# A change to a kernel

A Trainium2 kernel in Tile for eight cores. Each change is traced through the code before it is run; then its result is given, and at the end why.

## The inputs

From the reference program:

~~~python
D_MODEL = 1024
BATCH = 1
SEQ = 512
DEPTH = 2
GRID_W = 64
CTX_LEN = 256
HEAD_DIM = 64
NA_HEADS = 6
NA_WIN_R = 8
NA_WIN_C = 16
SG_GROUPS = 4
SG_CHUNK = 128
GQA_Q_HEADS = 6
GQA_KV_HEADS = 2
Q_BLOCK = 128
ROPE_THETA = 10000.0
D_A = NA_HEADS * HEAD_DIM
D_B = SG_GROUPS * HEAD_DIM
D_C = GQA_Q_HEADS * HEAD_DIM
D_MIX = D_A + D_B + D_C
D_KV_C = GQA_KV_HEADS * HEAD_DIM
IN_SIZES = (D_A, D_A, D_A, 2 * D_B, D_C, D_KV_C, D_KV_C)
D_IN = 3 * D_A + 2 * D_B + D_C + 2 * D_KV_C
D_FF = int(math.ceil(8 * D_MODEL / 3 / 256)) * 256
N_MOD = 6
ALPHA = (2 * DEPTH) ** 0.25
BETA = (8 * DEPTH) ** -0.25
LN_EPS = 1e-6
kernel_name = "hybrid_na_sgmlp_gqa_deepnorm_prefix"
_drawn_inputs = setup_float32
def setup_float32(seed: int = 0) -> dict:
    key = jax.random.key(0)
    ks = jax.random.split(key, 24)
    n = jax.random.normal
    f = jnp.float32
    return {
        "x": n(ks[0], (BATCH, SEQ, D_MODEL), f),
        "c": n(ks[1], (BATCH, D_MODEL), f),
        "ctx": n(ks[2], (BATCH, CTX_LEN, D_MODEL), f),
        "c_ctx": n(ks[3], (D_MODEL,), f),
        "w_mod": n(ks[4], (DEPTH, D_MODEL, N_MOD * D_MODEL), f) * (0.5 * D_MODEL ** -0.5),
        "b_mod": n(ks[5], (DEPTH, N_MOD * D_MODEL), f) * 0.02,
        "w_in": n(ks[6], (DEPTH, D_MODEL, D_IN), f) * D_MODEL ** -0.5,
        "rpb": n(ks[7], (DEPTH, NA_HEADS, 2 * NA_WIN_R - 1, 2 * NA_WIN_C - 1), f) * 0.02,
        "w_s": n(ks[8], (DEPTH, SG_GROUPS, SG_CHUNK, SG_CHUNK), f) * SG_CHUNK ** -0.5,
        "b_s": n(ks[9], (DEPTH, SG_GROUPS, SG_CHUNK), f) * 0.02,
        "g_sgu": 1.0 + 0.02 * n(ks[10], (DEPTH, D_B), f),
        "g_q": 1.0 + 0.02 * n(ks[11], (DEPTH, HEAD_DIM), f),
        "g_k": 1.0 + 0.02 * n(ks[12], (DEPTH, HEAD_DIM), f),
        "g_out": 1.0 + 0.02 * n(ks[13], (DEPTH, D_MIX), f),
        "w_o": n(ks[14], (DEPTH, D_MIX, D_MODEL), f) * (D_MIX ** -0.5 * BETA),
        "ln1_g": 1.0 + 0.02 * n(ks[15], (DEPTH, D_MODEL), f),
        "ln1_b": 0.02 * n(ks[16], (DEPTH, D_MODEL), f),
        "w_ffn_in": n(ks[17], (DEPTH, D_MODEL, 2 * D_FF), f) * D_MODEL ** -0.5,
        "w_ffn_out": n(ks[18], (DEPTH, D_FF, D_MODEL), f) * (D_FF ** -0.5 * BETA),
        "ln2_g": 1.0 + 0.02 * n(ks[19], (DEPTH, D_MODEL), f),
        "ln2_b": 0.02 * n(ks[20], (DEPTH, D_MODEL), f),
    }
def setup_float32(seed=0):
    import zlib
    import numpy as np
    out = dict(_drawn_inputs(seed))
    spreads = {}
    factors = {'b_mod': 3.26, 'rpb': 8.0, 'b_s': 8.0, 'g_sgu': 8.0, 'g_q': 8.0, 'g_k': 8.0, 'g_out': 8.0}
    for name, (base, spread) in spreads.items():
        noise = np.random.default_rng([zlib.crc32(name.encode()), seed]).standard_normal(out[name].shape)
        drawn = base * np.exp(spread * noise) if base else spread * noise
        out[name] = jnp.asarray(drawn.astype(out[name].dtype))
    for name, factor in factors.items():
        out[name] = (out[name] * factor).astype(out[name].dtype)
    return out
def setup_inputs():
    return {k: jnp.asarray(v).astype(jnp.bfloat16) for k, v in setup_float32(0).items()}
~~~

## The kernel

This version passes the check below. Parts that the changes do not touch are left out, as marked.

~~~python
import contextlib
import numpy as np
import concourse.bass as bass
from concourse import mybir
BF = mybir.dt.bfloat16
H = mybir.dt.float16
F32 = mybir.dt.float32
ALU = mybir.AluOpType
ACT = mybir.ActivationFunctionType
AX = mybir.AxisListType
G8 = [list(range(8))]
EPS = 1e-6
# ... lines 13 to 25 left out
def const_tables():
# ... lines 27 to 41 left out
    C = np.zeros((8, 96, 2, 2, 16), np.float32)
    S = np.zeros((8, 96, 2, 2, 16), np.float32)
    C[:, 64:] = 1.0
    C[:, :64, :, 0] = C[:, :64, :, 1] = cos.reshape(8, 64, 2, 16)
    S[:, :64, :, 0] = -sin.reshape(8, 64, 2, 16)
    S[:, :64, :, 1] = sin.reshape(8, 64, 2, 16)
    CS = np.stack([C.reshape(8, 96, 64), S.reshape(8, 96, 64)], 2)
    return J, mask, np.ascontiguousarray(CS)
def kernel(tc, ins, outs):
# ... lines 51 to 53 left out
    V, A, P, D = nc.vector, nc.scalar, nc.gpsimd, nc.sync
# ... lines 55 to 62 left out
    with (
        tc.sbuf_pool(name="cst", bufs=1) as cst,
        tc.sbuf_pool(name="wts", bufs=1) as wts,
        tc.sbuf_pool(name="act", bufs=1) as act,
        tc.sbuf_pool(name="wk", bufs=1) as wk,
        tc.psum_pool(name="psS", bufs=2) as psS,
        tc.psum_pool(name="psB", bufs=4) as psB,
        contextlib.ExitStack() as stack,
        contextlib.ExitStack() as stack2,
    ):
        def bank2(name):
            return psS.tile([128, 2, 512], F32, tag="S", name=name)
        def bank1(name, dt=F32):
            return psB.tile([128, 512 if dt == F32 else 1024], dt, tag="B", name=name)
        stack.enter_context(tc.manual_schedule(engines={mybir.EngineType.PE, mybir.EngineType.SP}))
        def gather(parts, stream=None):
            trig = []
            with tc.collective(replica_groups=G8, shared_outs=[p[0] for p in parts], sems=len(parts),
                               stream=stream) as cc:
                incs = []
                for (dst, src, pat), sem in zip(parts, cc.sems):
                    if pat is None:
                        incs.append(cc.remote_dma_broadcast_einops(dst, src, remote_sem=sem,
                                                                   rearrange="R P S F -> S P R F"))
                    else:
                        incs.append(cc.remote_dma_broadcast_einops(dst, src, remote_sem=sem, repeat=pat))
                    trig.append(cc.last_trigger)
# ... lines 90 to 92 left out
        def after(dma, trig):
            tc.add_manual_dep(dma.ins, trig.ins.name, SYNC, reason="weights stream behind the exchange")
# ... lines 95 to 98 left out
        xtok = act.tile([96, 1024], BF, name="xtok", tag="big", bufs=5)
        D.dma_start(out=xtok[0:64, :], in_=ins["x"][0])
        P.dma_start(out=xtok[64:96, :], in_=ins["ctx"][0])
# ... lines 102 to 104 left out
        def load_wm(l, j):
            t = wts.tile([128, 8, 256], BF, name=f"wm{l}{j}", tag="wm", bufs=2)
# ... lines 107 to 112 left out
        def load_brow(l):
            ds = []
            for j in range(3):
                lj = l * 3 + j
                dst = brow[0][:] if lj == 0 else brow[1][2 * lj - 2:2 * lj, :]
                if lj:
                    ds.append(D.dma_start(out=dst, in_=ins["b_mod"][l, bass.ds(pid * 256 + j * 2048, 256)].rearrange(
# ... lines 120 to 138 left out
        load_rr(0, P, nc.gpsimd.partition_id())
# ... lines 140 to 160 left out
        def warm(bank, n):
            for _ in range(2 * n):
                mm(bank[:, 0:256], lhsT=ident[:], rhs=wz[:], start=True, stop=True)
        th = wk.tile([16, 2, 128], F32, tag="fa", bufs=2, name="th")
# ... lines 165 to 173 left out
        pt = bank1("pt", H)
# ... lines 175 to 178 left out
        def bias_cols(i):
            n = (2, 10)[i]
            pb = bank1(f"pb{i}", BF)
# ... lines 182 to 200 left out
        def mod_blocks(name, blocks, defer=False):
            nb = len(blocks)
            ps = bank1(f"pm{name}")
# ... lines 204 to 210 left out
            for bi, (l, j) in enumerate(blocks):
                c0 = l * 6 + j * 2
                ready = V.tensor_tensor(snd[:, bi * 2:bi * 2 + 2, :], pv[:, bi * 2:bi * 2 + 2, :],
                                bcol[:, c0:c0 + 2].unsqueeze(2).to_broadcast([128, 2, 2]), op=ALU.add)
            rcv = cst.tile([128, 8, nb * 4], F32, name=f"mr{name}")
            tr = gather([(rcv[:], snd[:].rearrange("p a v -> p (a v)"), "R p f -> S p R f")])
            late = lambda: mod_cols(blocks, rcv)
            if defer:
                return (tr, late, ready)
            late()
            return tr
# ... lines 222 to 227 left out
        for d_ in [late_k] + load_win(0, [(768, 1152), (0, 384)]):
            after(d_, ready_a)
        p2 = (pid % 2) * 64
        p4 = (pid % 4) * 32
        def load_small(l):
            ds = []
            ds.append(D.dma_start(out=wsr[0:64, l], in_=ins["w_s"][l, :, bass.ds(p2, 64), :].rearrange("g p q -> p g q")))
            ds.append(D.dma_start(out=wsr[64:96, l],
                                  in_=ins["w_s"][l, :, bass.ds(p4, 32), :].rearrange("g p q -> p g q")))
            with nc.allow_non_contiguous_dma(reason="small bias load"):
                ds.append(D.dma_start(out=bsr[0:64, l], in_=ins["b_s"][l, :, bass.ds(p2, 64)].rearrange("g p -> p g")))
                ds.append(D.dma_start(out=bsr[64:96, l], in_=ins["b_s"][l, :, bass.ds(p4, 32)].rearrange("g p -> p g")))
# ... lines 240 to 243 left out
        def ln_gen(u, n, name, box, bank=None, tg=""):
            sq = wk.tile([128, 8, n], BF, tag=f"sq{n}{tg}", name=f"sq{name}")
            V.tensor_tensor(sq[:], u, u, op=ALU.mult)
            yield
            st = bank(f"st{name}")[:, 0] if bank else bank1(f"st{name}")
# ... lines 249 to 251 left out
            for k in range(8):
                mm(sv[:, 1, :], lhsT=ones[:], rhs=sq[:, k], start=(k == 0), stop=(k == 7))
# ... lines 254 to 266 left out
            box.append(d[:])
# ... lines 268 to 275 left out
        def expand(key, col):
            t = cst.tile([128, 8, 32], H, name=f"ex{key}".replace("(", "").replace(")", "").replace(", ", "_").replace("'", ""),
                         tag=f"ex{key[0]}{key[2]}")
            P.tensor_copy(t[:], col.unsqueeze(2).to_broadcast([128, 8, 32]))
# ... lines 280 to 296 left out
        def step(g):
            return next(g, StopIteration) is not StopIteration
        def fast(g):
            with tc.high_priority():
                return step(g)
        def drain(*gs):
            for g in gs:
                while fast(g):
                    pass
        biasb, wsx, wsc = [], [], []
        def bias_setup(l):
            pr_ = bank1(f"prr{l}", BF)
# ... lines 309 to 313 left out
            biasb.append(bb)
            pbks = []
            for q in range(2):
# ... lines 317 to 321 left out
                pbks.append(pbk)
                yield
            for q, pbk in enumerate(pbks):
                for b in range(2):
                    c0 = q * 32 + b * 16
                    V.tensor_tensor(
                        bb[:].rearrange("p a i c -> p (a i) c")[:, :, c0:c0 + 16],
                        pbk[:, b, 0:384].rearrange("p (c a) -> p a c", a=24),
                        maskt[:, c0:c0 + 16].unsqueeze(1).to_broadcast([128, 24, 16]), op=ALU.add)
                yield
        h = act.tile([128, 8, 96], H, tag="h", bufs=2, name="h0")
        A.activation(bag[:, 2:3], bag[:, 1:2], ACT.Ln, bias=epsc[0:96])
        A.activation(bag[:, 3:4], bag[:, 2:3], ACT.Exp, scale=-0.5)
        xh0 = act.tile([96, 1024], H, tag="big", bufs=5, name="xh0")
        V.tensor_scalar(xh0[:], xtok[:], bag[:, 0:1], bag[:, 3:4], op0=ALU.subtract, op1=ALU.mult)
        pxh = bank1("pxh", H)
        warm(bank1("pwm"), 1)
        for k in range(8):
            tp(pxh[:, k * 96:(k + 1) * 96], xh0[:, k * 128:(k + 1) * 128], identh[0:96, 0:96])
        px = bank1("px", BF)
        for k in range(8):
            tp(px[:, k * 96:(k + 1) * 96], xtok[:, k * 128:(k + 1) * 128], ident[0:96, 0:96])
        xT = act.tile([128, 8, 96], H, tag="xT", bufs=2, name="xT0")
        xhT = wk.tile([128, 8, 96], H, tag="rB", bufs=2, name="xhT0")
        V.tensor_copy(xhT[:].rearrange("p k t -> p (k t)"), pxh[:, 0:768])
        cols_a()
        m0 = modg[0, 0]
        ks = 6
        for k in range(ks, 8):
            for v, (a, b) in enumerate(((0, 64), (64, 96))):
                A.activation(h[:, k, a:b], xhT[:, k, a:b], ACT.Identity, bias=m0[:, 0, v, k:k + 1], scale=m0[:, 1, v, k:k + 1])
        for half, op in ((1, ALU.mult), (0, ALU.add)):
            for v, (a, b) in enumerate(((0, 64), (64, 96))):
                V.tensor_tensor(h[:, 0:ks, a:b], (xhT if half else h)[:, 0:ks, a:b],
                                m0[:, half, v, 0:ks].unsqueeze(2).to_broadcast([128, ks, b - a]), op=op)
        A.copy(xT[:].rearrange("p k t -> p (k t)"), px[:, 0:768])
        ropeC, ropeS = [], []
        def rope_tables(l, e):
            rc = cst.tile([96, 8, 64], F32, name=f"rc{l}")
            rsn = cst.tile([96, 8, 64], F32, name=f"rsn{l}")
            ropeC.append(rc)
            ropeS.append(rsn)
            for i, (a, b) in ((1, (6, 8)), (0, (0, 6))):
                g8 = cst.tile([96, 2, 64], F32, name=f"g8{l}{i}", tag="g8", bufs=2)
                e.tensor_scalar(g8[:, 0, :], gqk[:, i, l, :], 1.0 if i else 0.125, None, op0=ALU.mult)
                gv4 = g8[:].rearrange("p w (a s f) -> p w a s f", a=2, s=2)
                for s in range(2):
                    e.tensor_copy(gv4[:, 1, :, s, :], gv4[:, 0, :, 1 - s, :])
                for t, w in ((rc, 0), (rsn, 1)):
                    e.tensor_tensor(t[:, a:b, :], CSt[:, w, :].unsqueeze(1).to_broadcast([96, b - a, 64]),
                                    g8[:, w, :].unsqueeze(1).to_broadcast([96, b - a, 64]), op=ALU.mult)
                yield
        tabs0 = rope_tables(0, V)
        step(tabs0)
        bdx = act.tile([128, 6, 128], H, name="bdx")
        bdc = act.tile([128, 3, 2, 64], H, name="bdc")
        P.memset(bdx[:], 0.0)
        P.memset(bdc[:], 0.0)
        pc = [act.tile([128, 8, 96], H, name=f"pc{i}") for i in range(3)]
        for t in pc:
            P.memset(t[:], 0.0)
        gk, gvt, z2s, sh = {}, {}, {}, {}
        def drain_ret(g):
            while True:
                try:
                    next(g)
                except StopIteration as e:
                    return e.value
        def project_kv(*a):
            return drain_ret(kv_gen(*a))
        def kv_gen(l, p0, p1, name, gate=None, nw=0):
            w = win[l]
            n = p1 - p0
            pr_ = slice(p0, p1)
            if l not in gk:
                gk[l] = act.tile([128, 8, 4, 96], H, name=f"gk{l}", tag="gk")
                gvt[l] = act.tile([96, 8, 776], H, name=f"gv{l}", tag="gv")
            hh = h[:, :, p0:p1]
            tpos = dict(tile_position=(0, 64)) if p0 else {}
            pkv = bank1(f"pkv{name}")
            warm(pkv, nw)
            for k in range(8):
                mm(pkv[pr_, 0:256], lhsT=hh[:, k, :], rhs=w[:, k, 2048:2304], start=(k == 0), stop=(k == 7), **tpos)
            if p0 == 0:
                sh[l] = (wk.tile([96, 8, 64], H, tag="qr", name=f"qr{name}"),
                         wk.tile([96, 776], H, tag="vs", name=f"vs{name}"))
            qr, vs = sh[l]
            def rope(src, h0, h1, dsts):
                drain(rope_gen(src, h0, h1, dsts))
            def rope_gen(src, h0, h1, dsts):
                nh = h1 - h0
                qk = wk.tile([96, 384], F32, tag="rB", bufs=2, name=f"qk{name}{h0}")
                A.copy(qk[pr_, 0:nh * 64], src)
                sq = wk.tile([96, 384], F32, tag="rB", bufs=2, name=f"qsq{name}{h0}")
                A.activation(sq[pr_, 0:nh * 64], src, ACT.Square)
                ss = wk.tile([96, 8], F32, tag="qss", name=f"qss{name}{h0}")
                V.tensor_reduce(ss[pr_, 0:nh], sq[pr_, 0:nh * 64].rearrange("p (h c) -> p h c", c=64), axis=AX.X,
                                op=ALU.add)
                yield
                A.activation(ss[pr_, 0:nh], ss[pr_, 0:nh], ACT.Ln, scale=1.0 / 64, bias=epsc[pr_])
                A.activation(ss[pr_, 0:nh], ss[pr_, 0:nh], ACT.Exp, scale=-0.5)
                t1 = wk.tile([96, 384], F32, tag="rA", bufs=2, name=f"t1{name}{h0}")
                t2 = wk.tile([96, 384], F32, tag="rA", bufs=2, name=f"t2{name}{h0}")
                V.tensor_tensor(t1[pr_, 0:nh * 64], qk[pr_, 0:nh * 64],
                                ropeC[l][pr_, h0:h1, :].rearrange("p h c -> p (h c)"), op=ALU.mult)
                for s in range(2):
                    q5 = qk[pr_, 0:nh * 64].rearrange("p (h a s f) -> p (h a) s f", a=2, s=2, f=16)
                    t5 = t2[pr_, 0:nh * 64].rearrange("p (h a s f) -> p (h a) s f", a=2, s=2, f=16)
                    r5 = ropeS[l][pr_, h0:h1, :].rearrange("p h (a s f) -> p (h a) s f", a=2, s=2)
                    V.tensor_tensor(t5[:, :, s, :], q5[:, :, 1 - s, :], r5[:, :, s, :], op=ALU.mult)
                yield
                V.tensor_tensor(t1[pr_, 0:nh * 64], t1[pr_, 0:nh * 64], t2[pr_, 0:nh * 64], op=ALU.add)
                for a, b, dst in dsts:
                    V.tensor_tensor(dst, t1[pr_, a * 64:b * 64].rearrange("p (h c) -> p h c", c=64),
                                    ss[pr_, a:b].unsqueeze(2).to_broadcast([n, b - a, 64]), op=ALU.mult)
            rope(pkv[pr_, 0:128], 6, 8, [(0, 2, qr[pr_, 6:8, :])])
            kT = wk.tile([128, 4, 96], H, tag=f"kT{p0}", name=f"kT{name}")
            pkz = bank1(f"pk{name}")
            for pr in range(3):
                for k in range(8):
                    mm(pkz[:, pr * n:(pr + 1) * n], lhsT=w[:, k, 384 + pr * 128:384 + (pr + 1) * 128],
                       rhs=hh[:, k, :], start=(k == 0), stop=(k == 7))
            yield
            A.copy(kT[:, 0:3, 0:n], pkz[:, 0:3 * n].rearrange("p (a t) -> p a t", a=3))
            vaug = vs[:, 0:520].rearrange("p (h c) -> p h c", c=65)
            V.memset(vaug[pr_, :, 64:65], 1.0)
            pvv = bank1(f"pvv{name}")
            for k in range(8):
                mm(pvv[pr_, 0:384], lhsT=hh[:, k, :], rhs=w[:, k, 768:1152], start=(k == 0), stop=(k == 7), **tpos)
            A.copy(vaug[pr_, 6:8, 0:64], pkv[pr_, 128:256].rearrange("p (h c) -> p h c", c=64))
            A.copy(vaug[pr_, 0:6, 0:64], pvv[pr_, 0:384].rearrange("p (h c) -> p h c", c=64))
            pkt = bank1(f"pkt{name}", H)
            tp(pkt[:, 0:n], qr[pr_, 6:8, :].rearrange("p a c -> p (a c)"), identh[pr_, pr_])
            V.tensor_copy(kT[:, 3, 0:n], pkt[:, 0:n])
            if n == 96:
                kp = (gk[l][:].rearrange("p r a t -> p r (a t)"), kT[:].rearrange("p a t -> p (a t)"), "R p f -> S p R f")
            else:
                kp = (gk[l][:, :, :, p0:p1], kT[:, :, 0:n], "R p a t -> S p R a t")
            trig = gather([kp, (gvt[l][pr_, :, 0:520], vs[pr_, 0:520], "R p f -> S p R f")], stream="kv")
            if gate:
                gate(trig)
            return qr, rope_gen, vs
        def project_q(l, p0, p1, name, qr, rope):
            project_qa(l, p0, p1, name)
            drain(project_qc(l, p0, p1, name, qr, rope))
        def project_qa(l, p0, p1, name):
            w = win[l]
            n = p1 - p0
            pr_ = slice(p0, p1)
            hh = h[:, :, p0:p1]
            if True:
                pqa = bank1(f"pqa{name}")
                for pr in range(3):
                    for k in range(8):
                        mm(pqa[:, pr * n:(pr + 1) * n], lhsT=w[:, k, pr * 128:(pr + 1) * 128],
                           rhs=hh[:, k, :], start=(k == 0), stop=(k == 7))
                qa3 = pqa[:, 0:3 * n].rearrange("p (a t) -> p a t", a=3)
                for hf in range(2):
                    r = slice(hf * 64, hf * 64 + 64)
                    A.activation(bdx[r, 0:3, hf:128:2], qa3[r, :, 0:64], ACT.Copy, scale=0.125)
                    if n == 96:
                        A.activation(bdc[r, :, 0, hf * 32:hf * 32 + 32], qa3[r, :, 64:96], ACT.Copy, scale=0.125)
        def project_qc(l, p0, p1, name, qr, rope):
            w = win[l]
            pr_ = slice(p0, p1)
            hh = h[:, :, p0:p1]
            if True:
                pqc = bank1(f"pqc{name}")
                for k in range(8):
                    mm(pqc[pr_, 0:384], lhsT=hh[:, k, :], rhs=w[:, k, 1664:2048], start=(k == 0), stop=(k == 7))
                yield from rope(pqc[pr_, 0:384], 0, 6, [(b * 3, b * 3 + 3, qr[pr_, 0:6, :].rearrange("p (a b) c -> p b a c", b=2)[:, b])
                                             for b in range(2)])
        def flip_q(l, p0, p1, name, qr):
            n = p1 - p0
            pr_ = slice(p0, p1)
            if True:
                pqt = bank1(f"pqt{name}", H)
                for i in range(3):
                    tp(pqt[:, i * n:(i + 1) * n], qr[pr_, 2 * i:2 * i + 2, :].rearrange("p a c -> p (a c)"),
                       identh[pr_, pr_])
                q3 = pqt[:, 0:3 * n].rearrange("p (a t) -> p a t", a=3)
                for hf in range(2):
                    r = slice(hf * 64, hf * 64 + 64)
                    V.tensor_copy(bdx[r, 3:6, hf:128:2], q3[r, :, 0:64])
                    if n == 96:
                        V.tensor_copy(bdc[r, :, 1, hf * 32:hf * 32 + 32], q3[r, :, 64:96])
        def project_z(l, p0, p1, name, vs, gate=None):
            w = win[l]
            n = p1 - p0
            pr_ = slice(p0, p1)
            hh = h[:, :, p0:p1]
            if True:
                z = wk.tile([96, 512], F32, tag="z", name=f"z{name}")
                z2 = wk.tile([96, 512], F32, tag="z2", name=f"z2{name}")
                z2s[l] = z2
                for a, b in ((256, 512), (0, 256)):
                    pz = bank1(f"pz{name}{a}")
                    for k in range(8):
                        mm(pz[pr_, a:b], lhsT=hh[:, k, :], rhs=w[:, k, 1152 + a:1152 + b], start=(k == 0), stop=(k == 7))
                    zz, z2z = z[pr_, a:b], z2[pr_, a:b]
                    A.copy(zz, pz[pr_, a:b])
                    A.activation(z2z, pz[pr_, a:b], ACT.Square)
                    yield
                    V.tensor_scalar(z2z, z2z, 0.044715, 1.0, op0=ALU.mult, op1=ALU.add)
                    V.tensor_tensor(z2z, z2z, zz, op=ALU.mult)
                    V.tensor_scalar(z2z, z2z, -25.0, None, op0=ALU.max)
                    yield
                    sigmoid(z2z, z2z, z2z, scale=1.5957691216057308)
                    yield
                    V.tensor_tensor(z2z, z2z, zz, op=ALU.mult)
                    if a:
                        bs_ = wk.tile([96, 6], F32, tag="bst", name=f"bst{name}")
                        V.bn_stats(bs_[pr_], z2z)
                        bg = wk.tile([96, 4], F32, tag="bag", name=f"bag{name}")
                        V.bn_aggr(bg[pr_, 0:2], bs_[pr_])
                        yield
                        A.activation(bg[pr_, 2:3], bg[pr_, 1:2], ACT.Ln, bias=epsc[pr_])
                        A.activation(bg[pr_, 3:4], bg[pr_, 2:3], ACT.Exp, scale=-0.5)
                        yield
                        vn = wk.tile([96, 256], H, tag="vn", name=f"vn{name}")
                        V.tensor_scalar(vn[pr_], z2z, bg[pr_, 0:1], bg[pr_, 3:4], op0=ALU.subtract, op1=ALU.mult)
                        V.tensor_tensor(vs[pr_, 520:776], vn[pr_], gsg[pr_, l, :], op=ALU.mult)
                        tr_s = gather([(gvt[l][pr_, :, 520:776], vs[pr_, 520:776], "R p f -> S p R f")], stream="sg")
                        if gate:
                            gate(tr_s)
                        yield
# ... lines 548 to 552 left out
        def load_ffn(l):
# ... lines 554 to 557 left out
            ds.append(D.dma_start(out=wfo[l][:, 0:2, :],
                                  in_=ins["w_ffn_out"][l, 0:256, :].rearrange("(k p) n -> p k n", p=128)))
            ds.append(D.dma_start(out=wfo[l][0:96, 2, :], in_=ins["w_ffn_out"][l, 256:352, :]))
            return ds
        def gate0(trig):
            ds = load_win(0, [(1664, 2048), (1408, 1664)])
            ds.append(D.dma_start(out=gsg[:], in_=ins["g_sgu"][:, :].unsqueeze(0).broadcast_to([96, NL, 256])))
            ds += load_win(0, [(1152, 1408)])
            ds += load_brow(0) + load_brow(1) + [load_wm(0, 1), load_wm(0, 2)] + load_vrow() + load_small(0)
            for d_ in ds:
                after(d_, trig[0])
        def gate_s(trig):
            global_tr.append(trig)
        global_tr = []
        vcol = cst.tile([128, 5, NL, 8], F32, name="vcol")
        def cols():
            pvv_ = bank1("pvv_", BF)
            tp(pvv_[:, 0:80], vrow[:], ident[0:80, 0:80])
            V.tensor_copy(vcol[:].rearrange("p a l k -> p (a l k)"), pvv_[:, 0:80])
        def spat_setup(l):
            wx = cst.tile([64, 2, 4, 64], BF, name=f"wsx{l}", tag="wsx")
            pwx = bank1(f"pwx{l}")
            pw = pwx[0:64, 0:512].rearrange("q (h g p) -> q h g p", h=2, g=4)
            for hf in range(2):
                for g in range(4):
                    mm(pw[:, hf, g, :], lhsT=wsr[0:64, l, g, hf * 64:hf * 64 + 64], rhs=ident[0:64, 0:64],
                       start=True, stop=True)
            (V.tensor_copy if l else A.copy)(wx[:], pw)
            wsx.append(wx)
            if l == 0:
                wc = cst.tile([96, 4, 4, 32], BF, name=f"wsc{l}")
                pwc = bank1(f"pwc{l}")
                pw = pwc[64:96, 0:512].rearrange("q (h g p) -> q h g p", h=4, g=4)
                for qd in range(4):
                    for g in range(4):
                        mm(pw[:, qd, g, :], lhsT=wsr[64:96, l, g, qd * 32:qd * 32 + 32], rhs=ident[64:96, 64:96],
                           start=True, stop=True, tile_position=(64, 64))
                V.tensor_copy(wc[64:96], pw)
                wsc.append(wc)
        B0 = bias_setup(0)
        pj0 = project_kv(0, 0, 96, "j0", gate0, 4)
        drain(B0)
        project_qa(0, 0, 96, "j0")
        step(tabs0)
        z0 = project_z(0, 0, 96, "j0", pj0[2], gate_s)
        q0 = project_qc(0, 0, 96, "j0", pj0[0], pj0[1])
        def pv_(ob, PT, q0, qs, hd, u, l, tpos):
            vc0 = hd * 65 if u < 3 else 390 + (hd - 6) // 3 * 65
            for r in range(8):
                mm(ob, lhsT=PT[:, r, q0:q0 + qs[0]:qs[1]] if qs[1] > 1 else PT[:, r, q0:q0 + qs[0]],
# ... lines 608 to 610 left out
        def finish_gen(on, O, rows, c0, name):
            n = rows.stop - rows.start
            rden = wk.tile([96, 6], F32, tag="rden", bufs=2, name=f"rden{name}")
            Ov = O[rows, 0:390].rearrange("p (h c) -> p h c", c=65)
            V.reciprocal(rden[rows], Ov[:, :, 64])
            V.tensor_tensor(on[rows, c0:c0 + 384].rearrange("p (h c) -> p h c", c=64), Ov[:, :, 0:64],
                            rden[rows].unsqueeze(2).to_broadcast([n, 6, 64]), op=ALU.mult)
            yield
            yield from group_norm_gen(on, rows, c0, 384, name)
# ... lines 620 to 625 left out
        def group_norm_gen(on, rows, c0, width, name):
            junk = wk.tile([96, 384], BF, tag="junk", name=f"junk{name}")
            ssq = wk.tile([96, 2], F32, tag="ssq", bufs=2, name=f"ssq{name}")
            A.activation(junk[rows, 0:width], on[rows, c0:c0 + width], ACT.Square, accum_out=ssq[rows, 0:1])
# ... lines 630 to 632 left out
            V.tensor_scalar(on[rows, c0:c0 + width], on[rows, c0:c0 + width], ssq[rows, 1:2], None, op0=ALU.mult)
        def attention_x(l, on, plan, nwarm=4):
# ... lines 635 to 637 left out
            def scores(u):
                ks = u if u < 3 else 3
                S = bank2(f"S{l}{u}")
                if u == 0:
                    warm(S[:, 0], nwarm)
# ... lines 643 to 649 left out
            def rowmax(u):
                mx = wk.tile([128, 1], F32, tag="mx", bufs=4, name=f"mx{l}{u}")
                V.tensor_reduce(mx[:], Ss[u][:, :, 0:384], axis=AX.XY, op=ALU.max, negate=True)
                mxs[u] = mx
            def expo(u):
                Pms[u] = wk.tile([128, 8, 96], H, tag="Pm", bufs=2, name=f"Pm{l}{u}")
                S, mx = Ss[u], mxs[u]
                A.activation(Pms[u][:].rearrange("p (b r) c -> p b (r c)", b=2), S[:, :, 0:384], ACT.Exp, bias=mx[:])
            def flip(u):
                pT = bank1(f"pT{l}{u}", H)
# ... lines 660 to 662 left out
            def unload(u, on_dve):
                PTs[u] = wk.tile([96, 8, 128], H, tag="PT", bufs=2, name=f"PT{l}{u}")
                (V.tensor_copy if on_dve else A.copy)(PTs[u][:].rearrange("p r q -> p (r q)"), pTs[u][0:96, :])
            def values(u):
                if u % 3 == 0:
                    Os[u // 3] = bank1(f"O{l}{u}")
# ... lines 669 to 673 left out
            for op in plan:
                if not isinstance(op, str):
                    op()
                elif op[0] == "C":
                    unload(int(op[1]), op[2] == "d")
                elif op[0] == "W":
                    nwb[0] += 1
                    warm(bank1(f"wb{l}{nwb[0]}"), int(op[1]))
                elif op[0] == "N":
                    step(fin[int(op[1])])
                else:
                    dict(S=scores, M=rowmax, E=expo, F=flip, V=values)[op[0]](int(op[1]))
        def attention_c(l, on):
# ... lines 687 to 689 left out
            def scores(gi):
                S = bank2(f"Sc{l}{gi}")[:, 0]
# ... lines 692 to 695 left out
                mx = wk.tile([128, 1], F32, tag="mx", bufs=4, name=f"mxc{l}{gi}")
                V.tensor_reduce(mx[:], S[:, 0:256], axis=AX.X, op=ALU.max, negate=True)
                A.activation(pc[gi][:, :, 64:96], S[:, 0:256].rearrange("p (r c) -> p r c", c=32), ACT.Exp, bias=mx[:])
            def flip(gi):
# ... lines 700 to 702 left out
                PTs[gi] = wk.tile([96, 8, 128], H, tag="rB", bufs=2, name=f"PTc{l}{gi}")
# ... lines 704 to 736 left out
        def spatial(l, on, rows):
# ... lines 738 to 740 left out
            pmx = bank1(f"pmx{l}{rows.start}")
# ... lines 742 to 760 left out
        def merge_gen(l, on, rows, xin, dst, box, name, nw=0):
            n = rows.stop - rows.start
            v = rows.start // 64
            poT = bank1(f"poT{name}", H) if v == 0 else psS.tile([128, 2, 1024], H, tag="S", name=f"poT{name}")[:, 0]
            oT = wk.tile([128, 8, 64], H, tag="oT", name=f"oT{name}")
            if v == 0:
                py = [bank1(f"py{name}{b}") for b in range(2)]
# ... lines 768 to 770 left out
            wb = bank2(f"warm{name}")[:, 0] if nw else None
            for ka, kb in ((0, 5), (5, 8)) if v else ((0, 3), (3, 5), (5, 8)):
                for k in range(ka, kb):
                    if k == 3 and v == 0:
                        warm(bank1(f"wo{name}"), 3)
# ... lines 776 to 783 left out
            warm(wb, nw // 2)
            h2 = act.tile([128, 2, 8, 32], H, tag="h2", bufs=2, name=f"h2{name}")
            np_ = n // 32
            def half(i):
# ... lines 788 to 792 left out
                t = act.tile([128, 8, 8, 32], H, tag="big", bufs=5, name=f"hall{name}{i}")
                box.append((t, gather([(t[:].rearrange("p r k t -> p r (k t)"), h2[:, i].rearrange("p k t -> p (k t)"),
                                        "R p f -> S p R f")], stream=f"h{i}")))
            subs = [half(i) for i in range(np_)]
            while subs:
                for g in list(subs):
                    if step(g):
                        warm(wb, nw // 2)
# ... lines 801 to 803 left out
            if v == 0:
                warm(wb if nw else bank1(f"wm{name}"), 9 if nw else 5)
        yrs, tr_y = {}, {}
        def ffn_in(l, hall, f, gT, name):
            m = FT[f]
            ab = bank1(f"ab{name}{f}")
# ... lines 810 to 813 left out
            ac = wk.tile([128, 256], F32, tag="fa", bufs=2, name=f"fa{name}{f}")
            V.tensor_scalar(ac[0:m], ab[0:m, 0:256], -40.0, None, op0=ALU.max)
            sg = wk.tile([128, 256], F32, tag="fs", bufs=2, name=f"fs{name}{f}")
# ... lines 817 to 819 left out
        def ffn_out(l, gT, name):
            ys = act.tile([128, 8, 8, 32], H, tag="big", bufs=5, name=f"ys{name}")
            for d2 in range(4):
                py = bank1(f"pf{name}{d2}")
# ... lines 824 to 829 left out
                src = py[:].rearrange("p (d s t) -> p s d t", d=2, s=8)
                (A.copy if d2 % 2 else V.tensor_copy)(ys[:, :, d2 * 2:d2 * 2 + 2, :], src)
                if d2 == 1:
                    yield
            yr = act.tile([128, 8, 256], H, tag="big", bufs=5, name=f"yr{name}")
            tr_y[name] = gather([(yr[:], ys[:].rearrange("p s d t -> p s (d t)"), None)], stream="y")
            yrs[name] = yr
        def ffn_plan(l, srcs, plan):
            gTs, outs_ = {}, {}
            for op in plan:
                if not isinstance(op, str):
                    op() if callable(op) else step(op)
                elif op[0] == "o":
                    if op[1] not in outs_:
                        outs_[op[1]] = ffn_out(l, gTs[op[1]], f"{op[1]}{l}")
                    step(outs_[op[1]])
                else:
                    if op[1] == "0":
                        gTs[op[0]] = wk.tile([128, 3, 256], BF, tag="gT", bufs=2, name=f"gT{op[0]}{l}")
                    ffn_in(l, srcs[op[0]](), int(op[1]), gTs[op[0]], f"{op[0]}{l}")
        def post_gen(l, i, dst, x1, name, hdst=None):
            sl = slice(i * 32, i * 32 + 32)
            ps = bank1(f"ysum{name}")
            for r in range(8):
                mm(ps[:, 0:256], lhsT=identh[:], rhs=yrs[name][:, r, :], start=(r == 0), stop=(r == 7))
            yv = [(0, 8, ps[:, 0:256].rearrange("p (k t) -> p k t", k=8))]
            yield from twonorm_gen(dst[:, :, sl], x1[:, :, sl], yv, mcol(l, 5, i // 2, 32), 32, 3, l,
                                   ("m1", l + 1, i // 2), ("m0", l + 1, i // 2),
                                   hdst[:, :, sl] if hdst is not None else None, f"q{name}")
        XR, CR = slice(0, 64), slice(64, 96)
        ons = act.tile([96, 1024], H, name="ons", tag="ons")
        mods_b_cols = None
        def mods_b():
            bias_cols(1)
            nonlocal mods_b_cols
            tr, mods_b_cols, _ = mod_blocks("b", [(0, 1), (0, 2)], True)
            ds = load_wo(0) + load_ffn(0) + load_small(1) + load_rr(1) + [load_wm(1, 0), load_wm(1, 1)]
            for d_ in ds:
                after(d_, global_tr[0][0])
        def late_setup():
            cols()
            spat_setup(0)
        stack2.close()
        Q, Z = lambda: step(q0), lambda: step(z0)
        attention_x(0, ons, [
            "S0", "M0", "E0", "S1", "M1", "E1", "W4", "F0", "C0d", "S2", "M2", "E2", "F1", "C1a", "W1", "V0", Q, Z, "W1",
            "F2", "C2d", "V1", Q, Z, Z, Q, "W2", Z, Z, Z, "V2", "W1", lambda: flip_q(0, 0, 96, "j0", pj0[0]), mods_b, "W3",
            "S3", "M3", "E3", "S4", "M4", "E4", Z, "N2", "N2", "N2", "W1", "F3", "C3a", "S5", "M5", "E5", Z, "W1", "V3", "F4",
            "C4d", Z, "W2", "V4", Z, late_setup, "F5", "C5a", lambda: spat_in(0, XR), "W1", "V5",
            lambda: spatial(0, ons, XR), "N5", "N5", "N5"])
        mods_b_cols()
        expand_ln(0, 0)
        expand_mod(0, 4, 3, 0)
        expand_mod(0, 4, 3, 1)
        expand_ln(0, 1)
        x1 = act.tile([128, 8, 96], H, tag="x1", name="x10")
        hx, hc = [], []
        def chain_x():
            yield from merge_gen(0, ons, XR, xT[:, :, XR], x1[:, :, XR], hx, "x0")
        def chain_c():
            yield from attention_c(0, ons)
            spatial(0, ons, CR)
            yield
            yield from merge_gen(0, ons, CR, xT[:, :, CR], x1[:, :, CR], hc, "c0")
        X, C = chain_x(), chain_c()
        nx = 0
        while fast(X):
            nx += 1
            if nx < 4 or nx % 2 == 0:
                step(C)
        for d_ in load_win(1, [(384, 768), (2048, 2304), (768, 1152), (0, 384), (1664, 2048), (1152, 1664)]):
            after(d_, hx[1][1][0])
        xN = act.tile([128, 8, 96], H, tag="xT", bufs=2, name="xT1")
        h1 = act.tile([128, 8, 96], H, tag="h", bufs=2, name="h1")
        def mods_c():
            mod_blocks("c", [(1, 0), (1, 1)])
            expand_mod(1, 1, 0, 0)
            expand_mod(1, 1, 0, 1)
            after(load_wm(1, 2), hx[1][1][0])
        def late_wo():
# ... lines 910 to 950 stand in the diff
        x2 = act.tile([128, 8, 96], H, tag="x1", name="x11")
        hx = []
        drain(merge_gen(1, on2, XR, xN[:, :, XR], x2[:, :, XR], hx, "x1o", 4))
        allw = wts.tile([128, 8, 2304], BF, name="allw", tag="win")
        xF = act.tile([128, 8, 64], H, tag="xT", bufs=2, name="xF")
        def final(i, nm):
            sl = slice(i * 32, i * 32 + 32)
            yield from post_gen(1, i, xF, x2, nm)
            yield
            pf = bank1(f"pfin{i}", H)
            for k in range(8):
                tp(pf[0:32, k * 128:(k + 1) * 128], xF[:, k, sl], identh[:])
            fin = act.tile([32, 1024], BF, name=f"fin{i}", tag="big", bufs=5)
            V.tensor_copy(fin[:], pf[0:32, :])
            allx = allw[0:32, :, i * 1024:(i + 1) * 1024]
            gather([(allx, fin[:], "R p f -> S p R f")], stream="o")
            D.dma_start(out=out[0].rearrange("(r i p) d -> i p r d", p=32, i=2)[i], in_=allx)
# ... lines 968 to 971 stand in the diff
~~~

## The check

Each version is built for the chip and then run in the instruction-level simulator with its race detector on. The run must end, and the outputs must be finite and agree with the reference within bounds. A version can fail by a data race, a semaphore race, a deadlock, NaN or inf, wrong values, a read of memory that it has not written, or a refusal by the build. The simulator fills memory that was never written with NaN and refuses most reads of bytes that still belong to an earlier tile. Tile gives a tile its slot at its first write; tiles of one tag take their slots in the order in which the code first writes them, while other ready work may be reordered; a deadlock over slots is found when the kernel is built.

## Change 1, to the kernel above

~~~diff
--- before.py
+++ after.py
@@ -910,41 +910,49 @@
             wo1 = load_wo(1)
             after(wo1[0], hc[0][1][0])
             after(wo1[1], hc[0][1][0])
+        FC = lambda: fast(C)
         bs1 = bias_setup(1)
         Pa, Pb = post_gen(0, 0, xN, x1, "a0", h1), post_gen(0, 1, xN, x1, "b0", h1)
         ffn_plan(0, dict(a=lambda: hx[0][0], b=lambda: hx[1][0], c=lambda: hc[0][0]), [
-            C, "a0", C, "a1", "a2", C, lambda: drain(rope_tables(1, P)), "b0", C, "b1", C, "oa", mods_c, C, "b2", C, "oa",
-            lambda: drain(C), "ob", "ob", late_wo, bs1, bs1, bs1, lambda: spat_setup(1), "c0", Pa, "c1", Pa,
+            C, "a0", C, "a1", "a2", FC, lambda: drain(rope_tables(1, P)), "b0", FC, "b1", FC, "oa", mods_c, FC, "b2", FC,
+            "oa", lambda: drain(C), "ob", "ob", late_wo, Pa, lambda: warm(bank1("wfc"), 3), "c0", "c1", Pa,
             lambda: mod_blocks("d", [(1, 2)]), "c2", Pb, Pa, lambda: drain(Pa), "oc", Pb, "oc"])
         for d_ in load_ffn(1):
             after(d_, tr_y["c0"][0])
         h = h1
         Pc = post_gen(0, 2, xN, x1, "c0", h1)
         kv_done = []
-        fast(Pb)
-        drain(Pb, bs1)
-        kvx = kv_gen(1, 0, 64, "x1", None, 2)
+        Pc = post_gen(0, 2, xN, x1, "c0", h1)
+        kv_done = []
+        drain(Pb)
+        h = h1
+        warm(bank1("wq0"), 2)
+        fast(Pc)
+        warm(bank1("wq1"), 2)
+        fast(Pc)
+        kvx = kv_gen(1, 0, 64, "x1", None)
         step(kvx)
+        pjx = drain_ret(kvx)
+        step(bs1)
+        project_qa(1, 0, 64, "x1")
+        q1 = project_qc(1, 0, 64, "x1", pjx[0], pjx[1])
+        z1 = project_z(1, 0, 64, "x1", pjx[2], lambda tr: after(tr[0], kv_done[0][1]))
         fast(Pc)
-        pjx = drain_ret(kvx)
-        fast(Pc)
-        project_qa(1, 0, 64, "x1")
-        warm(bank1("wq1"), 5)
-        fast(Pc)
-        warm(bank1("wq2"), 5)
+        step(q1)
+        drain(bs1)
+        spat_setup(1)
+        step(z1)
         drain(Pc)
         with tc.high_priority(), tc.manual_schedule(engines={mybir.EngineType.DVE, mybir.EngineType.Activation}):
-            project_kv(1, 64, 96, "c1", kv_done.append, 1)
+            project_kv(1, 64, 96, "c1", kv_done.append, 2)
         expand_ln(1, 0)
         expand_mod(1, 4, 3, 0)
         expand_ln(1, 1)
-        q1 = project_qc(1, 0, 64, "x1", pjx[0], pjx[1])
-        z1 = project_z(1, 0, 64, "x1", pjx[2], lambda tr: after(tr[0], kv_done[0][1]))
         on2 = act.tile([96, 1024], H, name="on2", tag="ons")
         Q, Z = lambda: step(q1), lambda: step(z1)
         with tc.manual_schedule(engines={mybir.EngineType.DVE, mybir.EngineType.Activation}):
             attention_x(1, on2, [
-                Q, Q, "S0", "M0", Q, "S1", "E0", Z, "M1", lambda: flip_q(1, 0, 64, "x1", pjx[0]), Z, "E1", "F0", "C0d", "S2",
+                Q, "S0", "M0", Q, "S1", "E0", "M1", lambda: flip_q(1, 0, 64, "x1", pjx[0]), Z, "E1", "F0", "C0d", "S2",
                 "F1", Z, "M2", "C1a", "V0", Z, "E2", "S3", "F2", "M3", Z, "C2d", "V1", "E3", Z, "S4", "V2", "N2", "M4", "F3",
                 "C3a", "N2", "E4", "S5", "N2", Z, "F4", "M5", "C4d", Z, "V3", "E5", Z, "F5", "V4", Z, "C5a",
                 lambda: spat_in(1, XR), "V5", "N5", lambda: spatial(1, on2, XR), "N5", "N5"])
@@ -968,4 +976,11 @@
         Pa = final(0, "a1")
         ffn_plan(1, dict(a=lambda: hx[0][0], b=lambda: hx[1][0]), [
             "a0", "a1", "a2", "b0", "b1", "oa", "b2", "oa", "ob", "ob"])
-        drain(Pa, final(1, "b1"))
+        Pb = final(1, "b1")
+        fast(Pa)
+        fast(Pa)
+        warm(bank1("wf1"), 4)
+        fast(Pb)
+        drain(Pa)
+        warm(bank1("wf2"), 2)
+        drain(Pb)
~~~

### Trace

1. Hunks in order.
   - FFN plan of layer 0: some `C` steps become `FC` (high priority). `bs1, bs1, bs1` and `spat_setup(1)` leave the plan, a `warm` on a "B" bank enters, and the `Pa` steps move.
   - Before layer 1: `Pc` and `kv_done` are assigned twice. Two `fast(Pc)` steps with `warm` come before `kvx`. `step(bs1)`, `project_qa`, the creation of `q1` and `z1`, `step(q1)`, `drain(bs1)`, `spat_setup(1)` and `step(z1)` now stand before `project_kv(1, 64, 96, "c1", ...)`. Tags touched include "qss", "rA", "rB", "z", "z2", "wsx", PSUM "B".
   - The attention plan loses one `Q` and one `Z`.
   - Tail: `Pb` is named, and `warm(bank1("wf1"), 4)` and `"wf2"` are interleaved with `fast(Pa)` and `fast(Pb)`.

2. First hunk. `FC = lambda: fast(C)` calls the same generator through `tc.high_priority()`. In `ffn_plan`, `op() if callable(op) else step(op)` handles a lambda. `C` is still finished by `drain(C)` before "c0" reads `hc[0][0]`, so `hc` is filled. The step order of `C` does not change.

3. Is `biasb[1]` written before layer 1 attention? `bs1` is stepped once after `pjx`, then drained by `drain(bs1)`, then `spat_setup(1)` appends to `wsx`. Both precede `attention_x(1, ...)`, and the spatial step stands near the end of that plan. The names exist in time.

4. The duplicated `Pc = post_gen(0, 2, ...)` makes a second generator before the first has run. A generator body runs nothing until its first `next`, so the first one traces no instruction. `kv_done = []` is rebound before any use, and the lambda in `z1` reads the name late. Harmless.

5. Does `z1`'s gate read `kv_done[0][1]` too early? The gate runs after `gather(... stream="sg")`, several yields into the `a=256` pass. `step(z1)` reaches only the first yield, after `A.activation(z2z, ..., ACT.Square)`. `project_kv(..., kv_done.append, 2)` runs before the next `Z`, so the list then has its entry.

6. Count the trips of `q1`. `project_qc` does `yield from rope(...)`, and `rope_gen` has two yields:
   - trip 1: `A.copy(qk...)`, `A.activation(sq...)`, `V.tensor_reduce(ss...)`;
   - trip 2: Ln and Exp on `ss`, then `t1` and both halves of `t2`;
   - trip 3: `t1 += t2`, then two multiplications by `ss`.

   Before the change there were three `Q` in the plan, all after `project_kv "c1"`. Now `step(q1)` is trip 1, and the two remaining `Q` are trips 2 and 3. The total is still three.

7. The placement has changed: trip 1 is before `project_kv "c1"` and trips 2 and 3 are after it. `project_kv` is `drain_ret(kv_gen(...))`, and `kv_gen` calls `rope(pkv[pr_, 0:128], 6, 8, ...)`, which drains a whole `rope_gen` for "c1". So one complete rope runs in code order inside another rope that is only one third done. Question: do the work tags hold two ropes at once?

8. Slots, from `tc.sbuf_pool(name="wk", bufs=1)`:
   - `ss = wk.tile([96, 8], F32, tag="qss", ...)` gives no `bufs`, so "qss" has 1 slot.
   - `qk` and `sq`: tag "rB", 2 slots.
   - `t1` and `t2`: tag "rA", 2 slots.

   The tile call allocates a fresh `ss` on every rope; the different rows (0:64 for x1, 64:96 for c1) do not make two tiles share one slot.

9. Run "qss". q1's `ss` (here q1.ss) is first written by `V.tensor_reduce` in trip 1 and holds the single slot. Its last readers are the Ln and Exp of trip 2 and `ss[pr_, a:b].unsqueeze(2)...` in trip 3. The next tile of the tag is c1.ss, first written by c1's `V.tensor_reduce`. It needs q1.ss released, so it waits for trips 2 and 3 of `q1`.

10. Could the scheduler escape by moving trips 2 and 3 ahead of c1's reduce? Trips 2 and 3 are traced inside `tc.manual_schedule(engines={DVE, Activation})` of the attention block, and c1 in an earlier block of the same kind; each fixes the written order only inside itself, so this does not by itself put c1's reduce first. So take it that the two blocks could be interleaved. Tiles of a tag still get first writes in code order, and for "rA" that order is c1.t1, c1.t2, q1.t1, q1.t2.

11. Run "rA" under that assumption. c1.t1 and c1.t2 take both slots. c1.t2 frees after the addition `t1 += t2`, so q1.t1 can enter. q1.t2 needs c1.t1's slot, and c1.t1 is last read by the final multiplication, whose other operand is c1.ss. c1.ss waits for q1.ss. q1.ss is released only after q1's final multiplication, which reads q1.t1 after the addition of q1.t2. The cycle is q1.t2 → c1.t1 → c1.ss → q1.ss → q1.t2, so reordering does not open it.

12. "rB" tightens it further. After trip 1, q1.qk is held until trip 2's multiplications, while q1's `sq` is free after the reduce. c1.qk takes that slot, and c1's `sq` needs the one of q1.qk. That again needs trip 2, whose `t1` and `t2` stand behind c1's in "rA". c1.t1 and c1.t2 stay in place at least until c1's addition, and c1.t1 until c1.ss, which c1's `sq` must feed.

13. Is there any line between `step(q1)` and `project_kv "c1"` that advances `q1`? The lines are `drain(bs1)`, `spat_setup(1)`, `step(z1)`, `drain(Pc)`: none touches `q1`. `Q` first appears as the first plan entry, after the block. In the layer 0 code, `q0` is made after `project_kv(0, 0, 96, "j0", ...)` has returned, so no nested rope occurs there.

14. Remaining places. `step(z1)` early holds "z" and "z2", but c1's `kv_gen` writes neither. The "B" bank of `pqc` is read only by the copy and Square of trip 1, so it frees. In the tail, the generators `Pa` and `Pb` are drained in order, and each `warm` writes a fresh bank with `start=True` and reads only `ident` and `wz`. The inner lines of `post_gen`'s norm are left out, so overlap of its scratch between `Pa` and `Pb` cannot be settled here.

15. Weighing: the slot cycle of steps 9 to 11 is certain on every schedule, and lies in what the scheduler must place. A deadlock over slots is found at build, so it comes before any run-time fault. The forecast is a deadlock at the first write of c1's "qss" tile, or at its "rB" `sq` tile just before.

Verdict before the run: it deadlocks (chance of passing: 3 in 100).

### Result

The version deadlocked.

~~~text
concourse.bass_interp.DeadlockException: Deadlock detected!
Tile qsqc16_2577 (needed by I-2578, InstActivation from kernel.py::416) is waiting for a slot of tag 'rB' of pool 'wk' (bufs=2); all of that tag's slots are held by qkc16_2575, qkx10_2459.
If the tiles on a line above must be live at the same time, raise bufs= for their tag or give some of them another tag.
Core 0, ins I-2580, InstTensorReduce from kernel.py::418 deadlocked waiting for instruction I-2578, InstActivation from kernel.py::416 to complete in instruction I-2580
Core 0, ins I-2581, InstActivation from kernel.py::421 deadlocked waiting for instruction I-2580, InstTensorReduce from kernel.py::418 to complete in instruction I-2581
Core 0, ins I-2581, InstActivation from kernel.py::421 deadlocked waiting for instruction I-2578, InstActivation from kernel.py::416 to start in instruction I-2581
Core 0, ins I-2582, InstActivation from kernel.py::422 deadlocked waiting for instruction I-2581, InstActivation from kernel.py::421 to complete in instruction I-2582
Core 0, ins I-2585, InstTensorTensor from kernel.py::425 deadlocked waiting for instruction I-2580, InstTensorReduce from kernel.py::418 to start in instruction I-2585
Core 0, ins I-2586, InstTensorTensor from kernel.py::431 deadlocked waiting for instruction I-2585, InstTensorTensor from kernel.py::425 to start in instruction I-2586
Core 0, ins I-2587, InstTensorTensor from kernel.py::431 deadlocked waiting for instruction I-2585, InstTensorTensor from kernel.py::425 to start in instruction I-2587
Core 0, ins I-2587, InstTensorTensor from kernel.py::431 deadlocked waiting for instruction I-2586, InstTensorTensor from kernel.py::431 to start in instruction I-2587
Core 0, ins I-2588, InstTensorTensor from kernel.py::433 deadlocked waiting for instruction I-2585, InstTensorTensor from kernel.py::425 to complete in instruction I-2588
Core 0, ins I-2588, InstTensorTensor from kernels/tile_own_a9
~~~

## Trying a fix

Step 12 found it: qkx10_2459 is q1's qk, held for trip 2; qkc16_2575 is c1's; qsqc16_2577 is the "rB" tile I-2578 needs. The early step(q1) set it off, so trip 1 must follow c1's rope.

~~~diff
--- before.py
+++ after.py
@@ -939,5 +939,4 @@
         z1 = project_z(1, 0, 64, "x1", pjx[2], lambda tr: after(tr[0], kv_done[0][1]))
         fast(Pc)
-        step(q1)
         drain(bs1)
         spat_setup(1)
@@ -946,4 +945,5 @@
         with tc.high_priority(), tc.manual_schedule(engines={mybir.EngineType.DVE, mybir.EngineType.Activation}):
             project_kv(1, 64, 96, "c1", kv_done.append, 2)
+        step(q1)
         expand_ln(1, 0)
         expand_mod(1, 4, 3, 0)
~~~

The c1 rope is now traced whole before q1 writes its first "rB", "qss" or "rA" tile, so no rope waits on a later one. q1 still takes three trips: one after c1 and two in the plan. No tile or bank is added. The early z1 step uses other tags. The tail now interleaves two final generators, whose left-out norm tiles are the main remaining risk, though layer 0 interleaves Pa and Pb in the same way. Chance of passing: 83 in 100.

The patched version passed the check.

The patched version passed and was not run on a chip. The pass bears out that the half-done q1 rope around c1's caused the deadlock: only the place of `step(q1)` differs. It gives up one part of the change: the query projection's matmuls and trip 1 no longer precede the context block. "trip 1 must follow c1's rope" is too strong: finishing all three trips before that block, or separate tags, would also avoid the cycle.

## Why change 1 failed

The rule that decides the case comes from the code and the message together: a tag's slot is reused only after its tile's last reader, and here that reader is ordered behind the instruction that needs the slot. Before the change `q1` was created after the context `project_kv`, so no rope was half done while that call drained its own.

On a chip. The build stops while the instructions are being ordered, so no program exists and nothing reaches a chip.

The trace in hindsight. The forecast was right. Step 7 decided it by finding one whole rope inside another, and step 12 named the exact wait of the message. Step 15 put "qss" first; the message shows that "rB" is met first, as its "just before" allowed. The "qss" and "rA" cycles of steps 9 and 11 were reported by no run; the patched version closes them along with "rB", since no rope is left half done around the context rope. Step 14 left the overlap of the final norms' scratch open because lines are left out. The patched version, with the same tail, passed the check, so that doubt closes for the simulator.

To carry over. When a generator that holds pool tiles is stepped earlier, list the tiles still live at its yield and check whether code traced before its next step allocates from the same tags, above all when manual scheduling fixes the engines' order.
